# A change to a kernel

A Trainium2 kernel in Tile. Each change is traced through the code before it is run; then its result is given, and at the end why.

## The reference

~~~python
import math
import jax, jax.numpy as jnp
from jax import lax
import numpy as np
D_MODEL = 1024
BATCH = 1
SEQ = 1024
DEPTH = 2
CHUNK = 64
N_A_LAYERS = DEPTH // 2
N_B_LAYERS = DEPTH - N_A_LAYERS
RET_HEADS = 8
RET_QK_DIM = D_MODEL // RET_HEADS
RET_V_DIM = 2 * RET_QK_DIM
RET_QK_WIDTH = RET_HEADS * RET_QK_DIM
RET_WIDTH = RET_HEADS * RET_V_DIM
RET_IN_WIDTH = 2 * RET_QK_WIDTH + 2 * RET_WIDTH
DIFF_HEADS = 8
DIFF_HEAD_DIM = D_MODEL // (2 * DIFF_HEADS)
DIFF_V_DIM = 2 * DIFF_HEAD_DIM
DIFF_QK_WIDTH = DIFF_HEADS * 2 * DIFF_HEAD_DIM
DIFF_WIDTH = DIFF_HEADS * DIFF_V_DIM
DIFF_IN_WIDTH = DIFF_QK_WIDTH + DIFF_WIDTH
KV_WIDTH = DIFF_QK_WIDTH + DIFF_WIDTH
ROPE_THETA = 10000.0
Q_BLOCK = 128
EPS = 1e-6
kernel_name = "yoco_retention_diffattn_sandwich"
def rmsnorm(x, g):
    xf = x.astype(jnp.float32)
    y = xf * lax.rsqrt(jnp.mean(xf * xf, axis=-1, keepdims=True) + EPS)
    return (y * g.astype(jnp.float32)).astype(x.dtype)
def rope(x):
    s, dim = x.shape[1], x.shape[-1]
    half = dim // 2
    inv = ROPE_THETA ** (-jnp.arange(half, dtype=jnp.float32) / half)
    ang = jnp.arange(s, dtype=jnp.float32)[:, None] * inv[None, :]
    shape = (1, s) + (1,) * (x.ndim - 3) + (half,)
    cos = jnp.cos(ang).reshape(shape)
    sin = jnp.sin(ang).reshape(shape)
    xf = x.astype(jnp.float32)
    x1, x2 = xf[..., :half], xf[..., half:]
    return jnp.concatenate([x1 * cos - x2 * sin, x1 * sin + x2 * cos], axis=-1).astype(x.dtype)
def retention(q, k, v):
    b, s, h, dk = q.shape
    dv = v.shape[-1]
    n = s // CHUNK
    log_gamma = jnp.log1p(-jnp.exp2(-5.0 - jnp.arange(h, dtype=jnp.float32)))
    pos = jnp.arange(CHUNK, dtype=jnp.float32)
    diff = pos[:, None] - pos[None, :]
    decay_mask = jnp.where(diff[None] >= 0,
                           jnp.exp(jnp.maximum(diff, 0.0)[None] * log_gamma[:, None, None]),
                           0.0)
    q_decay = jnp.exp((pos[None, :] + 1.0) * log_gamma[:, None])[:, :, None]
    k_decay = jnp.exp((CHUNK - 1.0 - pos[None, :]) * log_gamma[:, None])[:, :, None]
    chunk_decay = jnp.exp(CHUNK * log_gamma)[None, :, None, None]
    def to_chunks(t):
        return t.astype(jnp.float32).reshape(b, n, CHUNK, h, t.shape[-1]).transpose(1, 0, 3, 2, 4)
    qc = to_chunks(q)
    kc = to_chunks(k) * (dk ** -0.5)
    vc = to_chunks(v)
    scores = jnp.einsum('nbhid,nbhjd->nbhij', qc, kc) * decay_mask[None, None]
    intra = jnp.einsum('nbhij,nbhje->nbhie', scores, vc)
    def step(state, inp):
        q_i, k_i, v_i = inp
        inter = jnp.einsum('bhcd,bhde->bhce', q_i * q_decay, state)
        state = state * chunk_decay + jnp.einsum('bhcd,bhce->bhde', k_i * k_decay, v_i)
        return state, inter
    state0 = jnp.zeros((b, h, dk, dv), jnp.float32)
    _, inter = lax.scan(step, state0, (qc, kc, vc))
    o = (intra + inter).transpose(1, 0, 3, 2, 4).reshape(b, s, h, dv)
    mu = jnp.mean(o, axis=-1, keepdims=True)
    var = jnp.mean(jnp.square(o - mu), axis=-1, keepdims=True)
    return (o - mu) * lax.rsqrt(var + EPS)
def diff_attention(q, k, v, lam):
    b, s, h, _, dh = q.shape
    dv = v.shape[-1]
    nblk = s // Q_BLOCK
    scale = dh ** -0.5
    qb = q.reshape(b, nblk, Q_BLOCK, h, 2, dh).transpose(1, 0, 2, 3, 4, 5)
    kf = k.astype(jnp.float32)
    vf = v.astype(jnp.float32)
    key_chunk = jnp.arange(s) // CHUNK
    neg = jnp.finfo(jnp.float32).min
    def block(args):
        q_i, i = args
        q_chunk = (i * Q_BLOCK + jnp.arange(Q_BLOCK)) // CHUNK
        mask = key_chunk[None, :] <= q_chunk[:, None]
        sc = jnp.einsum('bqhtd,bkhtd->bhtqk', q_i.astype(jnp.float32), kf) * scale
        p = jax.nn.softmax(jnp.where(mask, sc, neg), axis=-1)
        w = p[:, :, 0] - lam * p[:, :, 1]
        return jnp.einsum('bhqk,bkhe->bqhe', w, vf)
    out = lax.map(block, (qb, jnp.arange(nblk)))
    return out.transpose(1, 0, 2, 3, 4).reshape(b, s, h, dv)
def setup_inputs(seed: int = 0) -> dict:
    key = jax.random.key(seed)
    ks = jax.random.split(key, 16)
    f32 = jnp.float32
    def nrm(k, shape, scale):
        return jax.random.normal(k, shape, f32) * scale
    return {
        "x": nrm(ks[0], (BATCH, SEQ, D_MODEL), 1.0),
        "pre_norm": 1.0 + nrm(ks[1], (DEPTH, D_MODEL), 0.02),
        "post_norm": 1.0 + nrm(ks[2], (DEPTH, D_MODEL), 0.02),
        "w_in_a": nrm(ks[3], (N_A_LAYERS, D_MODEL, RET_IN_WIDTH), D_MODEL ** -0.5),
        "w_out_a": nrm(ks[4], (N_A_LAYERS, RET_WIDTH, D_MODEL), RET_WIDTH ** -0.5),
        "kv_norm": 1.0 + nrm(ks[5], (D_MODEL,), 0.02),
        "w_kv": nrm(ks[6], (D_MODEL, KV_WIDTH), D_MODEL ** -0.5),
        "w_in_b": nrm(ks[7], (N_B_LAYERS, D_MODEL, DIFF_IN_WIDTH), D_MODEL ** -0.5),
        "lam_q1": nrm(ks[8], (N_B_LAYERS, DIFF_HEAD_DIM), 0.1),
        "lam_k1": nrm(ks[9], (N_B_LAYERS, DIFF_HEAD_DIM), 0.1),
        "lam_q2": nrm(ks[10], (N_B_LAYERS, DIFF_HEAD_DIM), 0.1),
        "lam_k2": nrm(ks[11], (N_B_LAYERS, DIFF_HEAD_DIM), 0.1),
        "sub_norm_b": 1.0 + nrm(ks[12], (N_B_LAYERS, DIFF_V_DIM), 0.02),
        "w_out_b": nrm(ks[13], (N_B_LAYERS, DIFF_WIDTH, D_MODEL), DIFF_WIDTH ** -0.5),
    }
def reference(x, pre_norm, post_norm, w_in_a, w_out_a, kv_norm, w_kv, w_in_b,
              lam_q1, lam_k1, lam_q2, lam_k2, sub_norm_b, w_out_b):
    b, s, _ = x.shape
    k_shared = None
    v_shared = None
    for layer in range(DEPTH):
        h = rmsnorm(x, pre_norm[layer])
        if layer < N_A_LAYERS:
            proj = h @ w_in_a[layer]
            q = proj[..., :RET_QK_WIDTH].reshape(b, s, RET_HEADS, RET_QK_DIM)
            k = proj[..., RET_QK_WIDTH:2 * RET_QK_WIDTH].reshape(b, s, RET_HEADS, RET_QK_DIM)
            v = proj[..., 2 * RET_QK_WIDTH:2 * RET_QK_WIDTH + RET_WIDTH].reshape(b, s, RET_HEADS, RET_V_DIM)
            gate = proj[..., 2 * RET_QK_WIDTH + RET_WIDTH:]
            o = retention(rope(q), rope(k), v).reshape(b, s, RET_WIDTH)
            y = (o.astype(x.dtype) * jax.nn.silu(gate)) @ w_out_a[layer]
        else:
            j = layer - N_A_LAYERS
            if k_shared is None:
                kv = rmsnorm(x, kv_norm) @ w_kv
                k_shared = rope(kv[..., :DIFF_QK_WIDTH].reshape(b, s, DIFF_HEADS, 2, DIFF_HEAD_DIM))
                v_shared = kv[..., DIFF_QK_WIDTH:].reshape(b, s, DIFF_HEADS, DIFF_V_DIM)
            lambda_init = 0.8 - 0.6 * math.exp(-0.3 * layer)
            lam = (jnp.exp(jnp.sum(lam_q1[j].astype(jnp.float32) * lam_k1[j].astype(jnp.float32)))
                   - jnp.exp(jnp.sum(lam_q2[j].astype(jnp.float32) * lam_k2[j].astype(jnp.float32)))
                   + lambda_init)
            proj = h @ w_in_b[layer - N_A_LAYERS]
            q = rope(proj[..., :DIFF_QK_WIDTH].reshape(b, s, DIFF_HEADS, 2, DIFF_HEAD_DIM))
            gate = proj[..., DIFF_QK_WIDTH:]
            o = diff_attention(q, k_shared, v_shared, lam)
            o = rmsnorm(o, sub_norm_b[j]) * (1.0 - lambda_init)
            o = o.reshape(b, s, DIFF_WIDTH).astype(x.dtype)
            y = (o * jax.nn.silu(gate)) @ w_out_b[j]
        x = x + rmsnorm(y, post_norm[layer])
    return x
_drawn_inputs = setup_inputs
def setup_inputs(seed=0):
    import zlib
    import numpy as np
    out = dict(_drawn_inputs(seed))
    spreads = {}
    factors = {'kv_norm': 3.019, 'lam_k1': 8.0, 'lam_q2': 8.0, 'sub_norm_b': 5.363}
    for name, (base, spread) in spreads.items():
        noise = np.random.default_rng([zlib.crc32(name.encode()), seed]).standard_normal(out[name].shape)
        drawn = base * np.exp(spread * noise) if base else spread * noise
        out[name] = __import__('jax').numpy.asarray(drawn.astype(out[name].dtype))
    for name, factor in factors.items():
        out[name] = (out[name] * factor).astype(out[name].dtype)
    return out
~~~

## The kernel

This version passes the check below.

~~~python
import math
from contextlib import ExitStack
import numpy as np
import concourse.bass as bass
import concourse.tile as tile
from concourse import mybir
from concourse._compat import with_exitstack
from concourse.masks import make_identity
F32 = mybir.dt.float32
F32R = mybir.dt.float32r
AF = mybir.ActivationFunctionType
ALU = mybir.AluOpType
AX = mybir.AxisListType
P = 128
D = 1024
S = 1024
NC = S // P
NS = D // P
H = 8
DV = 256
EPS = 1e-6
LAM_INIT = 0.8 - 0.6 * math.exp(-0.3 * 1)
NEG = -3.0e38
def f32(ap):
    return ap.bitcast(F32)
@with_exitstack
def yoco_kernel(ctx: ExitStack, tc: tile.TileContext, a: dict):
    nc = tc.nc
    const = ctx.enter_context(tc.tile_pool(name="const", bufs=1))
    sb = ctx.enter_context(tc.tile_pool(name="sb", bufs=1))
    dram = ctx.enter_context(tc.tile_pool(name="dram", bufs=1, space=bass.MemoryType.DRAM))
    psum = ctx.enter_context(tc.tile_pool(name="psum", bufs=1, space=bass.MemoryType.PSUM))
    ogd = dram.tile([S, 2 * D], F32, name="ogd")
    y0d = dram.tile([S, D], F32, name="y0d")
    x2d = dram.tile([S, D], F32, name="x2d")
    og2d = dram.tile([S, D], F32, name="og2d")
    qd = dram.tile([H, 4, 64, S], F32, name="qd")
    kd = dram.tile([H, 2, 2, 64, S], F32, name="kd")
    vd = dram.tile([S, D], F32, name="vd")
    gd = dram.tile([S, D], F32, name="gd")
    uid = iter(range(1 << 30))
    BUFS = {"x": 4, "w": 12, "wa": 8, "st": 5, "k": 6, "m": 48, "u": 2}
    def sbuf(tag, shape, dt, nm):
        return sb.tile(shape, dt, name=f"{nm}_{next(uid)}", tag=tag, bufs=BUFS[tag])
    def xt(shape, nm, dt=F32R):
        return sbuf("x", shape, dt, nm)
    def wt(shape, nm, dt=F32R):
        return sbuf("w", shape, dt, nm)
    def wta(shape, nm, dt=F32R):
        return sbuf("wa", shape, dt, nm)
    def st_(shape, nm):
        return sbuf("st", shape, F32, nm)
    def kt(shape, nm, dt=F32):
        return sbuf("k", shape, dt, nm)
    def sm(n):
        return sbuf("m", [P, n], F32, "m")
    PB = {"g": 2, "s2": 2, "s": 1, "po": 1}
    def ps(tag, n=512):
        return psum.tile([P, n], F32, name=f"p{tag}_{next(uid)}", tag=tag, bufs=PB[tag])
    gains = const.tile([P, 25], F32, name="gains")
    g_pre0, g_pre1, g_kv, g_sub = gains[:, 0:8], gains[:, 8:16], gains[:, 16:24], gains[:, 24:25]
    ident = const.tile([P, P], F32, name="ident")
    mhalf = const.tile([P, 4], F32, name="mhalf")
    rstd = const.tile([P, NC], F32, name="rstd")
    avec = const.tile([P, NC, H], F32, name="avec")
    svec = const.tile([P, NC, H], F32, name="svec")
    s2vec = const.tile([P, NC, H], F32, name="s2vec")
    dvs = const.tile([P, 2, H], F32, name="dvs")
    mask = const.tile([P, P], F32, name="mask")
    def split(hi, lo, src, scale=None):
        if scale is None:
            nc.scalar.activation(hi, src, AF.Copy)
            nc.vector.tensor_tensor(out=lo, in0=src, in1=f32(hi), op=ALU.subtract)
        else:
            nc.scalar.activation(hi, src, AF.Copy, scale=scale)
            nc.vector.scalar_tensor_tensor(
                out=lo, in0=src, scalar=scale, in1=f32(hi), op0=ALU.mult, op1=ALU.subtract
            )
    def mm3(out, ops, first=True, last=True):
        n = 3 * len(ops)
        i = 0
        for lh, ll, rh, rl in ops:
            for l, r in ((lh, rh), (lh, rl), (ll, rh)):
                nc.tensor.matmul(out, l, r, start=(first and i == 0), stop=(last and i == n - 1))
                i += 1
    def rsqrt(out, in_, mul, add, n=1):
        t = sm(n)
        nc.vector.tensor_scalar(out=t, in0=in_, scalar1=mul, scalar2=add, op0=ALU.mult, op1=ALU.add)
        nc.gpsimd.tensor_tensor(out=out, in0=t, in1=mhalf[:, 0:n], op=ALU.pow)
    tabA = const.tile([P, 2 * S], F32, name="tabA", tag="tab")
    cosA = tabA[:, 0 : NC * 64].rearrange("p (c d) -> p c d", c=NC)
    ssinA = tabA[:, NC * 64 : NC * 192].rearrange("p (c e d) -> p c e d", c=NC, e=2)
    xT = [[xt([P, NS, 512], f"xT{th}{hl}") for hl in range(2)] for th in range(2)]
    def load_x(c, parts=1):
        th, o = c // 4, (c % 4) * P
        n = NS // parts
        st = st_([P, NS, P], "stx")
        for i in range(parts):
            sl = slice(i * n, (i + 1) * n)
            nc.sync.dma_start(st[:, sl], a["xT"][c, :, sl])
            split(xT[th][0][:, sl, o : o + P], xT[th][1][:, sl, o : o + P], st[:, sl])
    def stats_x(c):
        xr = st_([P, D], "xr")
        nc.sync.dma_start(xr, a["x"][c * P : (c + 1) * P, :])
        junk = kt([P, D], "junk")
        ssq = sm(1)
        nc.scalar.activation(junk, xr, AF.Square, accum_out=ssq)
        r = rstd[:, c : c + 1]
        rsqrt(r, ssq, 1.0 / D, EPS)
        nc.vector.tensor_scalar(out=avec[:, c, :], in0=dvs[:, 0, :], scalar1=r, scalar2=r, op0=ALU.mult, op1=ALU.mult)
        nc.vector.tensor_scalar(out=svec[:, c, :], in0=dvs[:, 1, :], scalar1=r, scalar2=None, op0=ALU.mult)
        nc.vector.tensor_tensor(out=s2vec[:, c, :], in0=svec[:, c, :], in1=svec[:, c, :], op=ALU.mult)
    def load_qkv(h, s, tiles):
        w = wt([P, 2, 512], f"wq{h}{s}")
        tiles.append(w)
        st = st_([P, 512], "stw")
        nc.sync.dma_start(st, a["wa"][h, s, :, 0:512])
        split(w[:, 0, :], w[:, 1, :], st, g_pre0[:, s : s + 1])
    def load_gate(h, s, tiles):
        w = wta([P, 2, 2, 256], f"wg{h}{s}")
        st = st_([P, 2, 256], "stg")
        nc.sync.dma_start(st, a["wa"][h, s : s + 2, :, 512:768].rearrange("s p c -> p s c"))
        for i in range(2):
            split(w[:, i, 0], w[:, i, 1], st[:, i], g_pre0[:, s + i : s + i + 1])
            tiles.append(w[:, i])
    def load_wa(h):
        wq, wg = [], []
        for s in range(NS):
            load_qkv(h, s, wq)
            if s % 2 == 1:
                load_gate(h, s - 1, wg)
        return wq, wg
    nc.sync.dma_start(gains, a["gains"])
    load_x(0, parts=2)
    wq, wg = [], []
    load_qkv(0, 0, wq)
    load_qkv(0, 1, wq)
    load_x(1)
    for s in range(2, NS):
        load_qkv(0, s, wq)
    make_identity(nc, ident)
    nc.vector.memset(mhalf, -0.5)
    nc.sync.dma_start(dvs, a["dvs"])
    nc.sync.dma_start(cosA, a["cosA"])
    nc.sync.dma_start(ssinA, a["ssinA"])
    stats_x(0)
    for s in range(0, NS, 2):
        load_gate(0, s, wg)
    nc.sync.dma_start(mask, a["mask"])
    load_x(2)
    stats_x(1)
    w_next = (wq, wg)
    def xs(c, s):
        th, o = c // 4, (c % 4) * P
        return xT[th][0][:, s, o : o + P], xT[th][1][:, s, o : o + P]
    def gemm_qkv(pqs, wq, slabs):
        for s in slabs:
            for c, pq in pqs:
                mm3(pq, [(*xs(c, s), wq[s][:, 0, :], wq[s][:, 1, :])], s == 0, s == NS - 1)
    def rotate(u):
        c = u["c"]
        pq, pp, wg = u["pq"], u["pp"], u["wg"]
        a1 = kt([P, 1024], "a1")
        r1, r2 = kt([P, 1024], "r1", F32R), kt([P, 768], "r2", F32R)
        t1, t2, qk, og = (a1[:, i * 256 : i * 256 + 256] for i in range(4))
        u.update(qk=qk, qkT=t1, sc=t2[:, 0:P], og=og)
        u["v"] = r1[:, 0:512].rearrange("p (a d) -> p a d", a=2)
        u["us"] = r1[:, 512:1024].rearrange("p (a d) -> p a d", a=2)
        u["kk"], u["qq"], u["ss"] = (r2[:, i * 256 : i * 256 + 256].rearrange("p (a d) -> p a d", a=2) for i in range(3))
        q4 = pq[:, 0:256].rearrange("p (f e d) -> p f e d", f=2, e=2)
        o4 = lambda t: t.rearrange("p (e f d) -> p f e d", e=2, f=2)
        cb = cosA[:, c, :].unsqueeze(1).unsqueeze(1).to_broadcast([P, 2, 2, 64])
        snb = ssinA[:, c].unsqueeze(2).to_broadcast([P, 2, 2, 64])
        nc.vector.tensor_tensor(out=o4(t1), in0=q4, in1=cb, op=ALU.mult)
        nc.vector.tensor_tensor(out=o4(t2), in0=q4[:, ::-1], in1=snb, op=ALU.mult)
        nc.gpsimd.tensor_tensor(out=qk, in0=t1, in1=t2, op=ALU.add)
        split(u["v"][:, 0, :], u["v"][:, 1, :], pq[:, 256:512], avec[:, c, u["h"] : u["h"] + 1])
    def gate_and_transpose(u):
        c, qk, qkT = u["c"], u["qk"], u["qkT"]
        pgt = u["pp"][:, 0:256]
        mm3(pgt, [(*xs(c, s), u["wg"][s][:, 0, :], u["wg"][s][:, 1, :]) for s in range(NS)])
        pt = ps("s", 256)
        nc.tensor.transpose(pt[:, 0:P], qk[:, 0:P], ident)
        nc.tensor.transpose(pt[:, P:256], qk[:, P:256], ident)
        nc.scalar.activation(qkT, pt, AF.Copy)
        nc.scalar.activation(u["og"], pgt, AF.Silu, scale=rstd[:, c : c + 1])
        if c < NC - 1:
            kk = u["kk"]
            nc.scalar.activation(kk[:, 0, :], qk[:, P:256], AF.Copy)
            nc.gpsimd.tensor_tensor(out=kk[:, 1, :], in0=qk[:, P:256], in1=f32(kk[:, 0, :]), op=ALU.subtract)
        if c > 0:
            qq = u["qq"]
            nc.scalar.activation(qq[:, 0, :], qkT[:, 0:P], AF.Copy)
            nc.gpsimd.tensor_tensor(out=qq[:, 1, :], in0=qkT[:, 0:P], in1=f32(qq[:, 0, :]), op=ALU.subtract)
    def score(u):
        qkT, sc, ss = u["qkT"], u["sc"], u["ss"]
        pS = ps("po", P)
        nc.tensor.matmul(pS, qkT[:, P:256], qkT[:, 0:P], start=True, stop=True)
        nc.vector.tensor_tensor(out=sc, in0=pS, in1=mask, op=ALU.mult)
        nc.scalar.activation(ss[:, 0, :], sc, AF.Copy)
        nc.vector.tensor_tensor(out=ss[:, 1, :], in0=sc, in1=f32(ss[:, 0, :]), op=ALU.subtract)
    state = {}
    def combine(u):
        h, c = u["h"], u["c"]
        v, us, kk, qq, ss, og = (u[x] for x in ("v", "us", "kk", "qq", "ss", "og"))
        g128 = (1.0 - 2.0 ** (-5.0 - h)) ** P
        pU, pk = u["pp"][:, 512:768], u["pp"][:, 768:1024]
        U = state.get("U")
        ops = [(ss[:, 0, :], ss[:, 1, :], v[:, 0, :], v[:, 1, :])]
        if c > 0:
            nc.scalar.activation(us[:, 0, :], U, AF.Copy, scale=g128)
            nc.vector.scalar_tensor_tensor(
                out=us[:, 1, :], in0=U, scalar=g128, in1=f32(us[:, 0, :]), op0=ALU.mult, op1=ALU.subtract
            )
            ops.append((qq[:, 0, :], qq[:, 1, :], us[:, 0, :], us[:, 1, :]))
        mm3(pU, ops)
        if c < NC - 1:
            mm3(pk, [(kk[:, 0, :], kk[:, 1, :], v[:, 0, :], v[:, 1, :])])
            Un = sbuf("u", [P, 256], F32, "U")
            if c == 0:
                nc.vector.tensor_copy(Un, pk)
            else:
                nc.vector.scalar_tensor_tensor(out=Un, in0=U, scalar=g128, in1=pk, op0=ALU.mult, op1=ALU.add)
            state["U"] = Un
        st6, mv, r = sm(6), sm(2), sm(1)
        nc.vector.bn_stats(st6, pU)
        nc.vector.bn_aggr(mv, st6)
        rsqrt(r, mv[:, 1:2], s2vec[:, c, h : h + 1], EPS)
        nc.vector.scalar_tensor_tensor(out=og, in0=pU, scalar=mv[:, 0:1], in1=og, op0=ALU.subtract, op1=ALU.mult)
        nc.vector.tensor_scalar(
            out=og, in0=og, scalar1=r, scalar2=svec[:, c, h : h + 1], op0=ALU.mult, op1=ALU.mult
        )
        nc.sync.dma_start(ogd[c * P : (c + 1) * P, h * DV : (h + 1) * DV], og)
    prev = None
    early = [ps("g"), ps("g")]
    gemm_qkv(list(enumerate(early)), w_next[0], range(NS))
    for i in range(H * NC):
        h, c = divmod(i, NC)
        if c == 0:
            wq, wg = w_next
        u = {"h": h, "c": c, "wg": wg, "pp": ps("s2", 1024)}
        u["pq"] = early[i] if i < 2 else ps("g")
        if i >= 2:
            gemm_qkv([(c, u["pq"])], wq, range(0, NS // 2))
        if prev:
            score(prev)
        if i >= 2:
            gemm_qkv([(c, u["pq"])], wq, range(NS // 2, NS))
        rotate(u)
        if prev:
            combine(prev)
        gate_and_transpose(u)
        prev = u
        if h == 0 and c + 2 < NC:
            if c + 3 < NC:
                load_x(c + 3)
            stats_x(c + 2)
        if c == (1 if h else 5) and h + 1 < H:
            w_next = load_wa(h + 1)
    score(prev)
    combine(prev)
    def load_wo(src, f, gain, hi, lo):
        st = st_([P, D], "sto")
        nc.sync.dma_start(st, src[f * P : (f + 1) * P, :])
        split(hi, lo, st, gain)
        return hi, lo
    def transposed(dst_h, dst_l, src):
        for q in range(2):
            pt = ps("s2", 512)
            for j in range(4):
                f = q * 4 + j
                nc.tensor.transpose(pt[:, j * P : (j + 1) * P], src[:, f * P : (f + 1) * P], ident)
            pv = pt.rearrange("p (j q) -> p j q", j=4)
            split(dst_h[:, q * 4 : q * 4 + 4, :], dst_l[:, q * 4 : q * 4 + 4, :], pv)
    def run(steps, lags):
        for i in range(NC + max(lags)):
            for f, lag in zip(steps, lags):
                if 0 <= i - lag < NC:
                    f(i - lag)
    gp0 = const.tile([P, D], F32, name="gp0", tag="gp")
    nc.sync.dma_start(gp0, a["post"][0:1, :].to_broadcast([P, D]))
    xw = [xt([P, 4, D], f"xw{hl}") for hl in range(2)]
    wo0 = [load_wo(a["woa"], f, None, xw[0][:, f, :], xw[1][:, f, :]) for f in range(4)]
    wo0 += [load_wo(a["woa"], f, None, wta([P, D], "woh"), wta([P, D], "wol")) for f in range(4, 8)]
    wo1 = []
    x2T = []
    T = {}
    def prep(grp, t):
        og = st_([P, D], "og")
        nc.sync.dma_start(og, ogd[t * P : (t + 1) * P, grp * D : (grp + 1) * D])
        oh, ol = kt([P, NS, P], "oh", F32R), kt([P, NS, P], "ol", F32R)
        transposed(oh, ol, og)
        T[t] = [og, oh, ol]
    def gemm0(t):
        og, oh, ol = T.pop(t)
        y = kt([P, D], "y")
        for hf in range(2):
            py = ps("g")
            cs = slice(hf * 512, hf * 512 + 512)
            mm3(py, [(oh[:, f, :], ol[:, f, :], wo0[f][0][:, cs], wo0[f][1][:, cs]) for f in range(8)])
            nc.scalar.activation(y[:, cs], py, AF.Copy)
        nc.sync.dma_start(y0d[t * P : (t + 1) * P, :], y)
        f = 8 + t
        wtag = wt if t < 6 else wta
        wo1.append(load_wo(a["woa"], f, None, wtag([P, D], "woh"), wtag([P, D], "wol")))
    def gemm1(t):
        ts_ = slice(t * P, (t + 1) * P)
        og, oh, ol = T[t]
        y = kt([P, D], "y")
        nc.sync.dma_start(y, y0d[ts_, :])
        xr = st_([P, D], "xr")
        nc.sync.dma_start(xr, a["x"][ts_, :])
        for hf in range(2):
            py = ps("g")
            cs = slice(hf * 512, hf * 512 + 512)
            mm3(py, [(oh[:, f, :], ol[:, f, :], wo1[f][0][:, cs], wo1[f][1][:, cs]) for f in range(8)])
            nc.vector.tensor_tensor(out=y[:, cs], in0=py, in1=y[:, cs], op=ALU.add)
        ssq, r = sm(1), sm(1)
        nc.scalar.activation(og, y, AF.Square, accum_out=ssq)
        rsqrt(r, ssq, 1.0 / D, EPS)
        nc.vector.scalar_tensor_tensor(out=y, in0=y, scalar=r, in1=gp0, op0=ALU.mult, op1=ALU.mult)
        nc.vector.tensor_tensor(out=xr, in0=y, in1=xr, op=ALU.add)
        nc.sync.dma_start(x2d[ts_, :], xr)
        ssq2, r2 = sm(1), sm(1)
        nc.scalar.activation(og, xr, AF.Square, accum_out=ssq2)
        rsqrt(r2, ssq2, 1.0 / D, EPS)
        nc.scalar.activation(y, xr, AF.Copy, scale=r2)
        T[t] = y
    def fin1(t):
        th, o = t // 4, (t % 4) * P
        if t % 4 == 0:
            x2T.append([xt([P, NS, 512], f"x2T{th}{hl}") for hl in range(2)])
        transposed(x2T[th][0][:, :, o : o + P], x2T[th][1][:, :, o : o + P], T.pop(t))
    run([lambda t: prep(0, t), gemm0], [0, 1])
    run([lambda t: prep(1, t), gemm1, fin1], [0, 1, 2])
    tabB = const.tile([P, 2 * S], F32, name="tabB", tag="tab")
    cosB, sinB = tabB[:, 0:S], tabB[:, S:]
    nc.sync.dma_start(cosB, a["cosB"])
    nc.sync.dma_start(sinB, a["sinB"])
    gp = const.tile([P, D], F32, name="gp1", tag="gp")
    def project(th):
        tk = slice(th * 512, th * 512 + 512)
        xh, xl = x2T[th]
        for p in range(4):
            for X in range(2):
                gain = g_pre1 if X == 0 else g_kv
                wb = []
                for s in range(NS):
                    st = st_([P, 512], "stb")
                    nc.sync.dma_start(st, a["wb"][X, p, s])
                    w = wt([P, 2, 512], f"wb{X}{p}{s}")
                    split(w[:, 0, :], w[:, 1, :], st, gain[:, s : s + 1])
                    wb.append(w)
                pab = []
                for half in range(2):
                    cs = slice(half * P, half * P + P)
                    pp = ps("g")
                    mm3(pp, [(wb[s][:, 0, cs], wb[s][:, 1, cs], xh[:, s, :], xl[:, s, :]) for s in range(NS)])
                    pab.append(pp)
                    yield 5.2
                pA, pB = pab
                scale = 0.125 if X == 0 else 1.0
                ta, tb = kt([P, 2, 512], "ta"), kt([P, 2, 512], "tb")
                for dst, src, tab in ((ta[:, 0], pA, cosB), (tb[:, 0], pA, sinB), (ta[:, 1], pB, sinB), (tb[:, 1], pB, cosB)):
                    nc.vector.scalar_tensor_tensor(
                        out=dst, in0=src, scalar=scale, in1=tab[:, tk], op0=ALU.mult, op1=ALU.mult
                    )
                nc.gpsimd.tensor_tensor(out=ta[:, 0], in0=ta[:, 0], in1=ta[:, 1], op=ALU.subtract)
                nc.gpsimd.tensor_tensor(out=tb[:, 0], in0=tb[:, 0], in1=tb[:, 1], op=ALU.add)
                for half, yy in enumerate((ta[:, 0], tb[:, 0])):
                    yhl = kt([P, 2, 512], "yhl", F32R)
                    split(yhl[:, 0], yhl[:, 1], yy)
                    r0 = half * 32
                    for hl in range(2):
                        for t in range(2):
                            rows = f32(yhl)[t * 64 : t * 64 + 64, hl, :]
                            if X == 0:
                                slot = 2 * t + (hl if t == 0 else 1 - hl)
                                dst = qd[2 * p : 2 * p + 2, slot, r0 : r0 + 32, tk]
                            else:
                                dst = kd[2 * p : 2 * p + 2, hl, t, r0 : r0 + 32, tk]
                            nc.sync.dma_start(dst, rows)
                vg = kt([P, 4, 256], "vg")
                for j in range(4):
                    c = th * 4 + j
                    js = slice(j * P, j * P + P)
                    pv = ps("g", 256)
                    mm3(pv, [(xh[:, s, js], xl[:, s, js], wb[s][:, 0, 256:], wb[s][:, 1, 256:]) for s in range(NS)])
                    if X == 1:
                        nc.vector.tensor_copy(vg[:, j], pv)
                    elif th == 0:
                        nc.scalar.activation(vg[:, j], pv, AF.Silu)
                    else:
                        nc.scalar.activation(vg[:, j], pv, AF.Copy)
                    yield 2.6
                dst = (gd if X == 0 else vd)[tk, p * 256 : p * 256 + 256].rearrange("(j q) e -> q j e", j=4)
                nc.sync.dma_start(dst, vg)
    nlam = const.tile([P, 1], F32, name="nlam")
    gsub = const.tile([P, 1], F32, name="gsub")
    def lambdas():
        lam = st_([P, 256], "lam")
        nc.sync.dma_start(lam, a["lam"].to_broadcast([P, 256]))
        le = sm(2)
        lp = st_([P, 2, 64], "lp")
        lv = lam.rearrange("p (a b d) -> p a b d", a=2, b=2)
        nc.vector.tensor_tensor(out=lp, in0=lv[:, :, 0, :], in1=lv[:, :, 1, :], op=ALU.mult)
        nc.vector.tensor_reduce(out=le, in_=lp, axis=AX.X, op=ALU.add)
        nc.scalar.activation(le, le, AF.Exp)
        nc.vector.tensor_tensor(out=nlam, in0=le[:, 1:2], in1=le[:, 0:1], op=ALU.subtract)
        nc.vector.tensor_scalar(out=nlam, in0=nlam, scalar1=-LAM_INIT, scalar2=None, op0=ALU.add)
        nc.vector.tensor_scalar(out=gsub, in0=g_sub, scalar1=1.0 - LAM_INIT, scalar2=None, op0=ALU.mult)
    arena = []
    def load_head(h, th):
        tk = slice(th * 512, th * 512 + 512)
        hs = slice(h * P, h * P + P)
        nt = 512 * (th + 1)
        q = wta([P, 2, 512], "q")
        nc.sync.dma_start(f32(q), qd[h, :, :, tk].rearrange("(t s) d k -> (s d) t k", t=2))
        if th == 0:
            kh = wta([P, 2, 512], "kh")
            kht = [kh[:, 0], kh[:, 1]]
            src = kd[h, 0, :, :, 0:nt].rearrange("t d k -> d t k")
            nc.sync.dma_start(f32(kh)[0:64], src)
            nc.sync.dma_start(f32(kh)[64:128], src)
            kv = wta([P, 2, 512], "kv")
            kl, v = kv[:, 0], f32(kv)[:, 1].rearrange("p (c e) -> p c e", c=4)
        else:
            kht = [wta([P, S], "kh"), wta([P, S], "kh")]
            for t in range(2):
                nc.sync.dma_start(f32(kht[t])[0:64], kd[h, 0, t])
                nc.sync.dma_start(f32(kht[t])[64:128], kd[h, 0, t])
            kl = wta([P, S], "kl")
            v = wta([P, NC, P], "v", F32)
        nc.sync.dma_start(f32(kl), kd[h, 1, :, :, 0:nt].rearrange("t d k -> (t d) k"))
        nc.sync.dma_start(v, vd[0:nt, hs].rearrange("(c p) e -> p c e", p=P))
        g = None
        if th == 0:
            g = wta([P, 4, P], "gt", F32)
            nc.sync.dma_start(g, gd[tk, hs].rearrange("(c p) e -> p c e", p=P))
        return q, kht, kl, v, g, sm(4), sm(4)
    def scores(n, j, th, hd):
        q, kht, kl, v, g, sq, r = hd
        nk = (th * 4 + j + 1) * P
        qs = slice(j * P, (j + 1) * P)
        nm, s_, rc, cf = sm(2), sm(2), sm(2), sm(1)
        Ps = [arena[0][:, n % 2 * 2 + t] for t in range(2)]
        for t in range(2):
            sc = ps("s2", 1024)
            rows = slice(t * 64, t * 64 + 64)
            for c0 in range(0, nk, 512):
                cs = slice(c0, min(nk, c0 + 512))
                nc.tensor.matmul(sc[:, cs], q[:, t, qs], kht[t][:, cs], start=True, stop=False)
                nc.tensor.matmul(sc[:, cs], q[rows, t, qs], kl[rows, cs], start=False, stop=True)
            nc.vector.memset(sc[0:64, nk - 64 : nk], NEG)
            nc.vector.tensor_reduce(out=nm[:, t : t + 1], in_=sc[:, :nk], axis=AX.X, op=ALU.max, negate=True)
            nc.scalar.activation(Ps[t][:, :nk], sc[:, :nk], AF.Exp, bias=nm[:, t : t + 1], accum_out=s_[:, t : t + 1])
        nc.vector.reciprocal(rc, s_)
        nc.vector.tensor_scalar(out=cf, in0=s_[:, 0:1], scalar1=rc[:, 1:2], scalar2=nlam, op0=ALU.mult, op1=ALU.mult)
        w = Ps[0]
        nc.vector.scalar_tensor_tensor(
            out=w[:, :nk], in0=Ps[1][:, :nk], scalar=cf, in1=w[:, :nk], op0=ALU.mult, op1=ALU.add
        )
        return w, rc
    def values(n, h, j, th, hd, w, rc):
        q, kht, kl, v, g, sq, r = hd
        b = th * 4 + j
        wT = arena[1][:, n % 2]
        ob = arena[1][:, 2 + n // 4 % 2].rearrange("p (o j e) -> p o j e", o=2, j=4)
        for k0 in range(0, b + 1, 4):
            kn = min(4, b + 1 - k0)
            pt = ps("s")
            for i in range(kn):
                nc.tensor.transpose(pt[:, i * P : (i + 1) * P], w[:, (k0 + i) * P : (k0 + i + 1) * P], ident)
            nc.scalar.activation(wT[:, k0 * P : (k0 + kn) * P], pt[:, : kn * P], AF.Copy)
        po = ps("po", P)
        for kb in range(b + 1):
            nc.tensor.matmul(po, wT[:, kb * P : (kb + 1) * P], v[:, kb, :], start=(kb == 0), stop=(kb == b))
        o = ob[:, 0, j]
        nc.scalar.activation(o, po, AF.Copy, scale=rc[:, 0:1])
        nc.scalar.activation(ob[:, 1, j], o, AF.Square, accum_out=sq[:, j : j + 1])
        last = th == 1 and h == H - 1
        if not last and j < 3:
            return
        j0, j1 = (j, j + 1) if last else (0, 4)
        m = j1 - j0
        rsqrt(r[:, j0:j1], sq[:, j0:j1], 1.0 / P, EPS, m)
        o, w_ = ob[:, 0, j0:j1], ob[:, 1, j0:j1]
        rb = r[:, j0:j1].unsqueeze(2).to_broadcast([P, m, P])
        if th == 0:
            nc.gpsimd.tensor_tensor(out=o, in0=o, in1=g[:, j0:j1], op=ALU.mult)
        nc.gpsimd.tensor_tensor(out=w_, in0=o, in1=rb, op=ALU.mult)
        t0 = th * 512
        dst = og2d[t0 + j0 * P : t0 + j1 * P, h * P : h * P + P].rearrange("(c p) e -> p c e", p=P)
        nc.sync.dma_start(dst, w_)
    def attention(units):
        prev = None
        n = 0
        for h, th in units:
            hd = load_head(h, th)
            for j in range(4):
                w, rc = scores(n, j, th, hd)
                if prev:
                    values(*prev)
                prev = (n, h, j, th, hd, w, rc)
                n += 1
                yield 0.55 * (th * 4 + j + 1)
        values(*prev)
    wob = []
    gp1 = const.tile([P, D], F32, name="gp1", tag="gp")
    def load_wob():
        nc.sync.dma_start(gp1, a["post"][1:2, :].to_broadcast([P, D]))
        t = [xt([P, 4, D], f"wob{hl}") for hl in range(2)]
        for f in range(4):
            wob.append(load_wo(a["wob"], f, gsub, t[0][:, f, :], t[1][:, f, :]))
        for f in range(4, 8):
            wob.append(load_wo(a["wob"], f, gsub, wt([P, D], "wobh"), wt([P, D], "wobl")))
    def out_prep(t):
        ts_ = slice(t * P, (t + 1) * P)
        og = st_([P, D], "og")
        nc.sync.dma_start(og, og2d[ts_, :])
        if t >= 4:
            g = st_([P, D], "g")
            nc.sync.dma_start(g, gd[ts_, :])
            nc.scalar.activation(g, g, AF.Silu)
            nc.vector.tensor_tensor(out=og, in0=og, in1=g, op=ALU.mult)
        oh, ol = kt([P, NS, P], "oh", F32R), kt([P, NS, P], "ol", F32R)
        for q in range(2):
            pt = ps("s")
            for j in range(4):
                f = q * 4 + j
                nc.tensor.transpose(pt[:, j * P : (j + 1) * P], og[:, f * P : (f + 1) * P], ident)
            pv = pt.rearrange("p (j q) -> p j q", j=4)
            split(oh[:, q * 4 : q * 4 + 4, :], ol[:, q * 4 : q * 4 + 4, :], pv)
        T[t] = oh, ol
    def out_gemm(t):
        ts_ = slice(t * P, (t + 1) * P)
        oh, ol = T.pop(t)
        y = kt([P, D], "y")
        xr = st_([P, D], "xr")
        nc.sync.dma_start(xr, x2d[ts_, :])
        sq2, sq, r = sm(2), sm(1), sm(1)
        junk = kt([P, 512], "junk")
        for hf in range(2):
            cs = slice(hf * 512, hf * 512 + 512)
            py = ps("g")
            mm3(py, [(oh[:, f, :], ol[:, f, :], wob[f][0][:, cs], wob[f][1][:, cs]) for f in range(8)])
            nc.scalar.activation(junk, py, AF.Square, accum_out=sq2[:, hf : hf + 1])
            nc.vector.tensor_tensor(out=y[:, cs], in0=py, in1=gp1[:, cs], op=ALU.mult)
            yield 5.6
        nc.vector.tensor_tensor(out=sq, in0=sq2[:, 0:1], in1=sq2[:, 1:2], op=ALU.add)
        rsqrt(r, sq, 1.0 / D, EPS)
        for hf in range(2):
            cs = slice(hf * 512, hf * 512 + 512)
            nc.vector.scalar_tensor_tensor(out=y[:, cs], in0=y[:, cs], scalar=r, in1=xr[:, cs], op0=ALU.mult, op1=ALU.add)
            nc.sync.dma_start(a["out"][ts_, cs], y[:, cs])
    def out_proj(ts):
        ts = list(ts)
        out_prep(ts[0])
        for i, t in enumerate(ts):
            if i + 1 < len(ts):
                out_prep(ts[i + 1])
            yield from out_gemm(t)
    def weave(main, side, ratio, steps=1 << 30):
        credit = 0.0
        for c in main:
            credit += c * ratio
            while credit > 0 and steps > 0:
                v = next(side, None)
                if v is None:
                    break
                credit -= v
                steps -= 1
    for _ in project(0):
        pass
    lambdas()
    arena += [xt([P, 4, S], f"arena{i}", F32) for i in range(2)]
    att = attention([(h, 0) for h in range(H)] + [(h, 1) for h in range(H)])
    weave(project(1), att, 0.63)
    load_wob()
    outs = out_proj(range(NC))
    weave(att, outs, 0.5, 6)
    for _ in outs:
        pass
def _constants():
    f = np.float32
    tok = np.arange(S, dtype=f)
    def table(half):
        inv = np.power(f(10000.0), -np.arange(half, dtype=f) / f(half))
        ang = tok[:, None] * inv[None, :]
        return np.cos(ang), np.sin(ang)
    c, s = table(64)
    cosA = np.ascontiguousarray(c.reshape(NC, P, 64).transpose(1, 0, 2))
    s = s.reshape(NC, P, 64).transpose(1, 0, 2)
    ssinA = np.ascontiguousarray(np.stack([-s, s], axis=2))
    c, s = table(32)
    cosB = np.ascontiguousarray(np.tile(c.T, (4, 1)))
    sinB = np.ascontiguousarray(np.tile(s.T, (4, 1)))
    lg = np.log1p(-np.exp2(-5.0 - np.arange(H)))
    pos = np.arange(P)[:, None] + 1.0
    dvs = np.stack([np.exp(-pos * lg[None, :]) * P**-0.5, np.exp(pos * lg[None, :])], axis=1)
    mask = (np.arange(P)[None, :] >= np.arange(P)[:, None]).astype(f)
    return {
        "cosA": cosA.astype(f),
        "ssinA": ssinA.astype(f),
        "cosB": cosB.astype(f),
        "sinB": sinB.astype(f),
        "dvs": np.ascontiguousarray(dvs).astype(f),
        "mask": mask,
    }
def _layout(i):
    x = np.asarray(i["x"])[0]
    xT = x.reshape(NC, P, NS, P).transpose(0, 3, 2, 1)
    w = np.asarray(i["w_in_a"])[0]
    q = w[:, 0:1024].reshape(D, H, 2, 64)
    k = w[:, 1024:2048].reshape(D, H, 2, 64)
    qk = np.stack([q, k], axis=3)
    v = w[:, 2048:4096].reshape(D, H, DV)
    g = w[:, 4096:6144].reshape(D, H, DV)
    wa = np.concatenate([qk.reshape(D, H, 256), v, g], axis=2)
    wa = wa.reshape(NS, P, H, 768).transpose(2, 0, 1, 3)
    wi = np.asarray(i["w_in_b"])[0]
    wkv = np.asarray(i["w_kv"])
    def rot(m):
        m = m.reshape(D, 4, 2, 2, 2, 32)
        return m.transpose(0, 1, 4, 3, 2, 5).reshape(D, 4, 256)
    wb = np.stack([np.concatenate([rot(m[:, :1024]), m[:, 1024:].reshape(D, 4, 256)], axis=2) for m in (wi, wkv)])
    wb = wb.reshape(2, NS, P, 4, 512).transpose(0, 3, 1, 2, 4)
    pre = np.asarray(i["pre_norm"])
    cols = [pre[0].reshape(NS, P).T, pre[1].reshape(NS, P).T, np.asarray(i["kv_norm"]).reshape(NS, P).T]
    cols.append(np.asarray(i["sub_norm_b"]).reshape(P, 1))
    lam = [np.asarray(i[k]).reshape(1, 64) for k in ("lam_q1", "lam_k1", "lam_q2", "lam_k2")]
    return {
        "x": x,
        "xT": xT,
        "wa": wa,
        "woa": np.asarray(i["w_out_a"])[0],
        "wb": wb,
        "wob": np.asarray(i["w_out_b"])[0],
        "gains": np.concatenate(cols, axis=1),
        "post": np.asarray(i["post_norm"]),
        "lam": np.concatenate(lam, axis=1),
    }
def kernel(**inputs):
    import concourse.bacc as bacc
    from concourse.bass_utils import run_bass_kernel_spmd
    host = {**_layout(inputs), **_constants()}
    nc = bacc.Bacc("TRN2", target_bir_lowering=False, num_devices=1)
    arrays, aps = {}, {}
    for name, v in host.items():
        v = np.ascontiguousarray(v)
        arrays[f"in_{name}"] = v
        aps[name] = nc.dram_tensor(f"in_{name}", v.shape, mybir.dt.from_np(v.dtype), kind="ExternalInput").ap()
    aps["out"] = nc.dram_tensor("out_0", (S, D), F32, kind="ExternalOutput").ap()
    with tile.TileContext(nc) as tc:
        yoco_kernel(tc, aps)
    r = run_bass_kernel_spmd(nc, [arrays], core_ids=[0])
    return np.asarray(r.results[0]["out_0"]).reshape(1, S, D)
~~~

## The check

Each version is built for the chip and then run in the instruction-level simulator with its race detector on. The run must end, and the outputs must be finite and agree with the reference within bounds. A version can fail by a data race, a semaphore race, a deadlock, NaN or inf, wrong values, a read of memory that it has not written, or a refusal by the build. The simulator fills memory that was never written with NaN and refuses most reads of bytes that still belong to an earlier tile. Tile gives a tile its slot at its first write; tiles of one tag take their slots in the order in which the code first writes them, while other ready work may be reordered; a deadlock over slots is found when the kernel is built.

## Change 1, to the kernel above

~~~diff
--- before.py
+++ after.py
@@ -338,6 +338,7 @@
     nc.sync.dma_start(cosB, a["cosB"])
     nc.sync.dma_start(sinB, a["sinB"])
     gp = const.tile([P, D], F32, name="gp1", tag="gp")
+    projected = set()
     def project(th):
         tk = slice(th * 512, th * 512 + 512)
         xh, xl = x2T[th]
@@ -395,6 +396,7 @@
                     yield 2.6
                 dst = (gd if X == 0 else vd)[tk, p * 256 : p * 256 + 256].rearrange("(j q) e -> q j e", j=4)
                 nc.sync.dma_start(dst, vg)
+            projected.add((th, p))
     nlam = const.tile([P, 1], F32, name="nlam")
     gsub = const.tile([P, 1], F32, name="gsub")
     def lambdas():
@@ -496,6 +498,8 @@
         prev = None
         n = 0
         for h, th in units:
+            while (th, h // 2) not in projected:
+                yield None
             hd = load_head(h, th)
             for j in range(4):
                 w, rc = scores(n, j, th, hd)
@@ -510,10 +514,12 @@
     def load_wob():
         nc.sync.dma_start(gp1, a["post"][1:2, :].to_broadcast([P, D]))
         t = [xt([P, 4, D], f"wob{hl}") for hl in range(2)]
-        for f in range(4):
-            wob.append(load_wo(a["wob"], f, gsub, t[0][:, f, :], t[1][:, f, :]))
-        for f in range(4, 8):
-            wob.append(load_wo(a["wob"], f, gsub, wt([P, D], "wobh"), wt([P, D], "wobl")))
+        for f in range(8):
+            if f < 4:
+                wob.append(load_wo(a["wob"], f, gsub, t[0][:, f, :], t[1][:, f, :]))
+            else:
+                wob.append(load_wo(a["wob"], f, gsub, wt([P, D], "wobh"), wt([P, D], "wobl")))
+            yield 1.0
     def out_prep(t):
         ts_ = slice(t * P, (t + 1) * P)
         og = st_([P, D], "og")
@@ -560,6 +566,9 @@
             if i + 1 < len(ts):
                 out_prep(ts[i + 1])
             yield from out_gemm(t)
+    def chain(*gens):
+        for g in gens:
+            yield from g
     def weave(main, side, ratio, steps=1 << 30):
         credit = 0.0
         for c in main:
@@ -567,6 +576,7 @@
             while credit > 0 and steps > 0:
                 v = next(side, None)
                 if v is None:
+                    credit = 0.0
                     break
                 credit -= v
                 steps -= 1
@@ -575,10 +585,9 @@
     lambdas()
     arena += [xt([P, 4, S], f"arena{i}", F32) for i in range(2)]
     att = attention([(h, 0) for h in range(H)] + [(h, 1) for h in range(H)])
-    weave(project(1), att, 0.63)
-    load_wob()
-    outs = out_proj(range(NC))
-    weave(att, outs, 0.5, 6)
+    weave(project(1), att, 0.8)
+    outs = chain(load_wob(), out_proj(range(NC)))
+    weave(att, outs, 0.8, 8 + 6)
     for _ in outs:
         pass
 def _constants():
~~~

### Trace

1. Hunks in diff order.
 - `projected = set()`: a build-time Python set. No buffer.
 - `projected.add((th, p))`: at the indentation of the `for X` statement, so it runs once per `p`, after X=0 and X=1.
 - `attention`: `while (th, h // 2) not in projected: yield None` before `load_head`. Touches the emission point of reads of `qd`, `kd`, `vd`, `gd`.
 - `load_wob`: one loop over f=0..7, now a generator yielding 1.0 after each. Touches `gp1`, tag "x" (2 tiles), tag "w" (8 tiles), tag "st" (8 tiles).
 - `chain`: Python only.
 - `weave`: `credit = 0.0` on None.
 - Driver: ratios 0.8, side stream `chain(load_wob(), out_proj(range(NC)))`, step cap 14. Alters interleaving on tags "m", "s", "g", "st", "k".

2. The gate. Which DRAM bytes does head h at th=1 need? `kd[h, 0, t]` over all S, `kd[h, 1, :, :, 0:nt]`, `qd[h, :, :, tk]`, and `vd[0:nt, hs]` with `hs` = h*128.. . The writers are `qd[2 * p : 2 * p + 2, ...]`, `kd[2 * p : 2 * p + 2, ...]` and `vd` columns `p * 256 : p * 256 + 256`. Heads 2p and 2p+1 therefore belong to p = h//2. The X=1 write of `vd`, `nc.sync.dma_start(dst, vg)`, is the last statement of the X body, and the add follows it. For th=0 units, `for _ in project(0)` exhausts the generator first, so (0,0)..(0,3) are all present. Every read is emitted after its write, and Tile orders the DRAM tile accesses.

3. Can None reach `credit += c * ratio` when `att` is the main stream? That would be a Python error. `weave(project(1), att, 0.8)` loops until `project(1)` raises StopIteration. After the last yield (j=3, X=1, p=3) the generator is resumed, emits the `vg` DMA and adds (1,3). All keys are then present, so the gate never yields None in the second weave. Closed.

4. The first weave by hand. `project(1)` yields per (p, X) 5.2+5.2+4*2.6 = 20.8, so p ends at 41.6, 83.2, 124.8 and 166.4. Attention at th=0 costs 8*5.5 = 44; each th=1 head costs 0.55*(5+6+7+8) = 14.3.
 - Head 0, th=1 needs credit above 44, main above 55: p=0 is done.
 - Head 2 needs 72.6, main above 90.75: p=1 is done at 83.2.
 - Head 4 needs 101.2, main above 126.5; the yield at 124.8 gives 99.84, and the next, at 130.0, comes after the add of (1,2).
 - Head 6 needs 129.8; the yield at 163.8 gives 131.04 while (1,3) is absent. Attention yields None and credit becomes 0. At 166.4 the credit of 2.08 again meets None.
 So the gate fires only here, and heads 6 and 7 at th=1 remain. Without the gate head 6 would have read `vd` before its write; with it this cannot occur.

5. Does a gated attention hold slots that `project(1)` needs? The pending `prev` keeps `arena`, "wa" and "m" tiles. `project` takes "st", "w", "k" and PSUM "g" only. Attention takes "wa", "m", "s2", "s", "po". The sets are disjoint, so the delay cannot close a cycle. Closed.

6. Second weave, by hand, credits at 0.8: attention steps give 2.2, 2.64, 3.08, 3.52, twice.
 - Step 1: 2.2, three loads, -0.8. Step 2: 1.84, two loads, -0.16. Step 3: 2.92, three loads, -0.08; all 8 loads done.
 - Step 4: 3.44, first out step, -2.16. Step 5: 0.04, second, -5.56. Step 6: -2.92. Step 7: 0.16, third, -5.44. Step 8: -1.92.
 The third out step finishes `out_gemm(0)`, emits `out_prep(2)` and the first half of `out_gemm(1)`.

7. Does `out_prep` read `og2d` rows before they are written? `nc.sync.dma_start(og, og2d[ts_, :])` reads all heads of rows t*128.. . For t<4 these are th=0 rows; the last, head 7 at j=3, is emitted by `values(*prev)` during the first th=1 step, inside the first weave. For t>=4 head 7 at th=1 is needed. Here only t up to 2 is read in the weave. Even at the cap, 14 steps are exactly 8 load yields plus 6, ending after the second yield of `out_gemm(2)` with `out_prep(3)` emitted. t=4 is met only in `for _ in outs`, after attention ran `values(*prev)`. Closed by the cap.

8. `wob` before use: `chain` drains `load_wob` (8 appends) before `out_proj` starts, so `wob[f]` for f=0..7 exists, and `gp1` is written by the first call. `gsub` was written by `lambdas()`. In both branches the operands of `load_wo` are those of the earlier code.

9. Slots of tag "x", bufs 4. The two arena tiles took slots released by `x2T[0]`; the two `wob` tiles need those of `x2T[1]`, last read in `project(1)`. The first `next(side)` of the second weave follows the end of that generator. Code order stays x2T, arena, wob. Tag "w", 12 bufs: eight `wob` halves follow the last `wb` tiles, and attention takes none. Tag "st", 5 bufs: each loader tile dies in its `split`. No held tile blocks them.

10. Tags live across yields. Tag "k", 6 bufs: `oh, ol` of t and t+1 plus `y` and `junk` make six, and attention takes none. `out_prep(t+2)` is emitted only after `out_gemm(t)` has its last use of four of them. Tag "m", 48 bufs: does `sq2`, live over two yields, meet too many attention tiles? The third out step comes at attention step 7; only step 8 (four tiles plus a `rsqrt` temporary or two) and the final `values` follow before it resumes. For `out_gemm(0)` it spans steps 4 to 7: at most three steps of four tiles, two for a head, and a few temporaries. A head's `sq` spans five scores calls, about 20 tiles, plus about 8 from the side. All are well below 48.

11. PSUM: "s" with one buffer is shared by `values` and `out_prep`; each tile is filled and evacuated before a yield or the next allocation in code order. "g" in `out_gemm` is read by `activation` and `tensor_tensor` before its yield. The Trainium skill states that ScalarE and VectorE on one bank × quadrant at once collide, and that nothing arbitrates; both read `py`. Tile's bank tracking serializes two engines on one tensor's bank, so the moved reads keep their order.

12. Forecast. No arithmetic instruction changed, only emission order, so values should agree. The riskiest new access is the read of `kd`/`vd` for head 6 at th=1, which the faster ratio would place too early; `while (th, h // 2) not in projected` closes it. The second, `og2d` rows for t>=4, is closed by the cap of 8 + 6. No fault was found; a pass is expected.

Verdict before the run: it passes the check (chance of passing: 94 in 100).

### Result

The version passed the check.

## Why change 1 passed

A near version produced NaN or inf:

~~~text
NonfiniteError: vd_72 has 65536 nan elements, 50%
~~~

From that version to this one:

~~~diff
--- before.py
+++ after.py
@@ -339,4 +339,5 @@
     nc.sync.dma_start(sinB, a["sinB"])
     gp = const.tile([P, D], F32, name="gp1", tag="gp")
+    projected = set()
     def project(th):
         tk = slice(th * 512, th * 512 + 512)
@@ -396,4 +397,5 @@
                 dst = (gd if X == 0 else vd)[tk, p * 256 : p * 256 + 256].rearrange("(j q) e -> q j e", j=4)
                 nc.sync.dma_start(dst, vg)
+            projected.add((th, p))
     nlam = const.tile([P, 1], F32, name="nlam")
     gsub = const.tile([P, 1], F32, name="gsub")
@@ -497,4 +499,6 @@
         n = 0
         for h, th in units:
+            while (th, h // 2) not in projected:
+                yield None
             hd = load_head(h, th)
             for j in range(4):
@@ -573,4 +577,5 @@
                 v = next(side, None)
                 if v is None:
+                    credit = 0.0
                     break
                 credit -= v
@@ -582,6 +587,6 @@
     att = attention([(h, 0) for h in range(H)] + [(h, 1) for h in range(H)])
     weave(project(1), att, 0.8)
-    outs = out_proj(range(NC))
-    weave(att, chain(load_wob(), outs), 0.8, 8 + 6)
+    outs = chain(load_wob(), out_proj(range(NC)))
+    weave(att, outs, 0.8, 8 + 6)
     for _ in outs:
         pass
~~~

The riskiest access is `load_head`'s read of `vd[0:nt, hs]` at th=1, which `project(1)` is still filling while attention is woven in. Rule: a read gets data only if its writer is emitted earlier. By the code, `vd` for p is written by the last statement of the X=1 body.

At 0.8, head 6's load falls due once main exceeds 129.8/0.8 = 162.25, at the yield at 163.8. There p=3, X=1 has finished j=2, so `nc.sync.dma_start(dst, vg)` is not yet emitted. The `kd` rows already are.

The message fits: 65536 = 512 × 128 elements, half of a 1024 × 128 read, so rows 512 to 1023 were unwritten. It names `vd_72` but not the head; head 6 follows from the arithmetic. Now `while (th, h // 2) not in projected` holds head 6 until `projected.add((th, p))`, after that DMA. In the passing kernel the ratio 0.63 protected the read: 166.4 × 0.63 = 104.8, below 129.8.

The near version also passed a temporary `chain(load_wob(), outs)`. By Python's rules, dropping it when `weave` returns closes `outs`, so the final loop would emit nothing. Its run did not report that. Binding `outs` to the chain avoids it.

On a chip. No chip run of this version is shown, and a pass in the simulator leaves that open.

The trace in hindsight. The forecast was right. Step 4 decided it: the yield at 163.8 gives credit 131.04 against 129.8 while (1,3) is absent, which is the early `vd` read that the near version's message shows.

Step 10 is false in "about 8 from the side": recounted by `sm` calls, head 6's span meets 3 side "m" tiles (`sq2, sq, r`) and head 7's meets 4 (one `rsqrt` temporary, then three). Its "five scores calls" counts from `load_head`; `sq` is first written, and so takes its slot, in `values` at j=0, which leaves at most three later scores calls, about 12 tiles. Its conclusion against 48 stands.

Step 12 is false in naming `kd` beside `vd`: the `kd` rows of p=3 are emitted before the yield at 158.6, so at 163.8 only the `vd` read was early.

The pass settles, for the simulator, the doubts on slots of "x", "w", "k" and "m", the `og2d` order under the cap of 14, and the `py` reads. No step rested on left-out lines.

To carry over. When a change speeds up a generator woven beside the one that writes its inputs, compute the yield at which each read falls due and check that its writing DMA, often after the last yield of a group, is already emitted or gated for.
